# A change to a kernel

A Trainium2 kernel in Tile. Each change is traced through the code before it is run; then its result is given, and at the end why.

## The inputs

From the reference program:

~~~python
D_MODEL = 2048
BATCH = 1
SEQ = 256
DEPTH = 1
CHUNK = 64
Q_BLOCK = 128
EPS = 1e-6
MLA_HEADS = 8
MLA_Q_RANK = 512
MLA_KV_RANK = 512
MLA_NOPE = 128
MLA_ROPE = 64
MLA_V = 128
ROPE_THETA = 10000.0
MLA_WIDTH = MLA_HEADS * MLA_V
GLA_HEADS = 4
GLA_DK = 128
GLA_DV = 256
GLA_GATE_RANK = 16
GLA_GATE_NORMALIZER = 16.0
GLA_KEY = GLA_HEADS * GLA_DK
GLA_VAL = GLA_HEADS * GLA_DV
D_FF = 5632
N_MOD = 9
IN_SPLITS = (MLA_Q_RANK, MLA_KV_RANK, MLA_ROPE,
             GLA_KEY, GLA_KEY, GLA_VAL,
             GLA_GATE_RANK, GLA_VAL,
             D_MODEL, D_MODEL)
D_IN = sum(IN_SPLITS)
kernel_name = 'hybrid_mla_gla_macaron_adaln'
~~~

The reference program's inputs, by name, type and shape:

~~~text
x: float32 [1, 256, 2048]
c: float32 [1, 2048]
positions: int32 [1, 256]
w_ada: float32 [1, 2048, 18432]
b_ada: float32 [1, 18432]
g_ffn1: float32 [1, 2048]
w1_a: float32 [1, 2048, 5632]
w3_a: float32 [1, 2048, 5632]
w2_a: float32 [1, 5632, 2048]
g_mix: float32 [1, 2048]
w_in: float32 [1, 2048, 8272]
g_q_lat: float32 [1, 512]
w_uq: float32 [1, 512, 1536]
g_qn: float32 [1, 128]
g_qr: float32 [1, 64]
g_kv_lat: float32 [1, 512]
w_ukv: float32 [1, 512, 2048]
g_kn: float32 [1, 128]
g_kr: float32 [1, 64]
w_gk_up: float32 [1, 16, 512]
b_gk: float32 [1, 512]
g_gla: float32 [1, 256]
w_proj_a: float32 [1, 1024, 2048]
w_proj_b: float32 [1, 1024, 2048]
w_out: float32 [1, 2048, 2048]
g_ffn2: float32 [1, 2048]
w1_b: float32 [1, 2048, 5632]
w3_b: float32 [1, 2048, 5632]
w2_b: float32 [1, 5632, 2048]
g_final: float32 [1, 2048]
~~~

## The kernel

This version passes the check below. Parts that the changes do not touch are left out, as marked.

~~~python
import math
from contextlib import ExitStack, nullcontext
import numpy as np
import concourse.bass as bass
import concourse.tile as tile
from concourse import mybir
from concourse._compat import with_exitstack
F32 = mybir.dt.float32
F32R = mybir.dt.float32r
I32 = mybir.dt.int32
AF = mybir.ActivationFunctionType
ALU = mybir.AluOpType
AX = mybir.AxisListType
PSUM = bass.MemoryType.PSUM
P = 128
D = 2048
S = 256
TB = 2
KT = D // P
DFF = 5632
NC_FF = DFF // 512
H = 8
EPS = 1e-6
NEG = -3.0e38
MAGIC = 1.5 * 2.0 ** 23
# ... lines 26 to 28 left out
R_GQR, R_GKR, R_GGLA, R_FREQ = 0, 64, 128, 384
NPRO = 6
GROUPS = (1, 5, 10)
STARTS = [sum(GROUPS[:g]) for g in range(len(GROUPS))]
EVERY = [(c, wi) for c in range(NPRO) for wi in range(2)]
FRONT = [[], EVERY[-4:], EVERY[:4]]
def opening_order():
    slots = []
    for gi, (k0, nk) in enumerate(zip(STARTS, GROUPS)):
        by_row = nk - 2 if gi == len(GROUPS) - 1 else nk
        last = FRONT[gi + 1] if gi + 1 < len(GROUPS) else []
        slots += [(gi, *e, k0 + k) for k in range(by_row) for e in FRONT[gi]]
        slots += [(gi, *e, k0 + k) for e in FRONT[gi] for k in range(by_row, nk)]
        slots += [(gi, *e, k0 + k) for e in EVERY if e not in FRONT[gi] + last for k in range(nk)]
        slots += [(gi, *e, k0 + k) for e in last for k in range(nk)]
    return [slots[q:q + 4] for q in range(0, len(slots), 4)]
@with_exitstack
def layer_kernel(ctx: ExitStack, tc: tile.TileContext, a: dict):
    nc = tc.nc
    PE, ACT, DVE, POOL, SP = nc.tensor, nc.scalar, nc.vector, nc.gpsimd, nc.sync
    const = ctx.enter_context(tc.tile_pool(name="const", bufs=1))
    wk = ctx.enter_context(tc.tile_pool(name="wk", bufs=2, reuse_waits="tile"))
    raws = ctx.enter_context(tc.tile_pool(name="raws", bufs=3, reuse_waits="tile"))
    hl = ctx.enter_context(tc.tile_pool(name="hl", bufs=6, reuse_waits="tile"))
    hTp = ctx.enter_context(tc.tile_pool(name="hTp", bufs=1, reuse_waits="tile"))
    psA = ctx.enter_context(tc.tile_pool(name="psA", bufs=2, space=PSUM, reuse_waits="tile"))
    psB = ctx.enter_context(tc.tile_pool(name="psB", bufs=4, space=PSUM, reuse_waits="tile"))
    def bank(name):
        return psB.tile([P, 512], F32, tag="bank", name=name)
    def acc_tile(name):
        return psA.tile([P, TB, 512], F32, tag="acc", name=name)
    def wkA(name):
        return wk.tile([P, 1024], F32, tag="wA", name=name)
    def wkB(name):
        return wk.tile([P, 1024], F32, tag="wB", name=name)
    x_sb = const.tile([P, TB, D], F32, name="x_sb")
    small = const.tile([P, 604], F32, name="small")
    cT, ident, cols, tri, strict, ind = (small[:, 0:16], small[:, 16:144], small[:, 144:346], small[:, 346:474],
                                         small[:, 474:602], small[:, 602:604])
    mhalf = const.tile([P, 16], F32, name="mhalf")
    POOL.memset(mhalf, -0.5)
    mod = const.tile([P, 144], F32, name="mod")
    rows = const.tile([P, 160], F32, name="rows")
    posi = const.tile([P, TB], I32, name="posi")
    ab = [const.tile([P, 2 * KT], F32, name=f"ab{i}") for i in range(3)]
    def rstd_of(dst, ss, n, width):
        t = wk.tile([P, 16], F32, tag="st", name="var", bufs=4)
        DVE.tensor_scalar(t[:, :width], ss, scalar1=1.0 / n, scalar2=EPS, op0=ALU.mult, op1=ALU.add)
        POOL.tensor_tensor(dst, t[:, :width], mhalf[:, :width], op=ALU.pow)
    def load_unit(ap, width=2048, pool=None):
        raw = pool() if pool else raws.tile([P, 2048], F32, tag="raw", name="raw")
        SP.dma_start(raw[:, :width], ap)
        return raw
    last_cast = [None]
    def split_raw(raw, src_cols, n):
        res = []
        per = max(1, (src_cols // n) // 2)
        k = 0
        while k * n < src_cols:
            w = min(per * n, src_cols - k * n)
            wh = hl.tile([P, 1024], F32R, tag="wh", name="wh")
            wl = hl.tile([P, 1024], F32R, tag="wl", name="wl")
            src = raw[:, k * n:k * n + w]
            last_cast[0] = ACT.copy(wh[:, :w], src)
            DVE.tensor_tensor(wl[:, :w], src, wh[:, :w].bitcast(F32), op=ALU.subtract)
            for q in range(w // n):
                res.append((wh[:, q * n:(q + 1) * n], wl[:, q * n:(q + 1) * n]))
            k += w // n
        return res
    def unit_parts(ap, nkt, n):
        return split_raw(load_unit(ap, nkt * n), nkt * n, n)
    def mm3(out, xh, xl, wh, wl, start, stop):
        PE.matmul(out, xh, wh, start=start, stop=False)
        PE.matmul(out, xh, wl, start=False, stop=False)
        PE.matmul(out, xl, wh, start=False, stop=stop)
    rate = [0.0, 0.0]
    def gemm(acc, units, n=512, tbm=None, mid=None, hook=None):
        total = sum(u[1] for u in units)
        tbm = tbm or (0, 0)
        i = 0
        held = []
        def run(tb, parts, i, xs, k0):
            for j, (wh, wl) in enumerate(parts):
                xh, xl = xs(k0 + j, tb)
                out = acc[tb][:, :n] if isinstance(acc, list) else acc[:, tb, :n]
                mm3(out, xh, xl, wh, wl, start=(i + j == 0), stop=(i + j == total - 1))
        for ui, (ap, nkt, k0, xs) in enumerate(units):
            if hook and ui in hook:
                hook[ui]()
            parts = unit_parts(ap, nkt, n)
            if tbm[0] <= ui < tbm[1]:
                held.append((parts, i, xs, k0))
                run(0, *held[-1])
                if ui == tbm[1] - 1:
                    if mid:
                        mid()
                    for h in held:
                        run(1, *h)
            else:
                for j, part in enumerate(parts):
                    if hook and j > 0 and ui + j / nkt in hook:
                        hook[ui + j / nkt]()
                    for tb in range(TB):
                        run(tb, [part], i + j, xs, k0 + j)
            i += nkt
            rate[1] += rate[0]
            while rate[1] >= 1.0:
                fill(1)
                rate[1] -= 1.0
        if hook and len(units) in hook:
            hook[len(units)]()
    ada_q = []
    ada_done = set()
    def ada_unit(c_bc, j, kt, pool=None):
        ada_done.add((j, kt))
        raw = load_unit(a["w_ada"][j, kt], pool=pool)
        dst = mod[:, j * 16 + kt:j * 16 + kt + 1]
        DVE.scalar_tensor_tensor(out=raw, in0=raw, scalar=1.0, in1=c_bc, op0=ALU.mult,
                                 op1=ALU.mult, accum_out=dst)
    def fill(k):
        while k > 0 and ada_q:
            ada_q.pop(0)()
            k -= 1
    def need(j, kt):
        while (j, kt) not in ada_done:
            fill(1)
    def q_ada(c_bc, j):
        for kt in range(KT):
            ada_q.append(lambda kt=kt: ada_unit(c_bc, j, kt))
    warm = []
    pacc = []
    def keep_warm(n):
        for _ in range(n):
            tc.keep_in_program_order(PE.matmul(warm[0], warm[1], warm[1], start=True, stop=True))
    def load_c(pool, first=False):
        c_bc = pool.tile([P, D], F32, tag="cbc", name="c_bc")
        if not first:
            ACT.dma_start(c_bc, a["c"].to_broadcast([P, D]))
            ACT.activation(c_bc, c_bc, AF.Silu)
            return c_bc
        SP.dma_start(small[:, 0:144], a["small"][:, 0:144])
        ones = hl.tile([P, 1024], F32, tag="wh", name="ones")[:, :P]
        POOL.memset(ones, 1.0)
        warm.extend([pacc[0][:, 0, 0:P], ones])
        ACT.activation(mod[:, 0:16], mhalf, AF.Silu)
        sT = wk.tile([P, 16], F32, tag="st", name="silu_c", bufs=4)
        ACT.activation(sT, cT, AF.Silu)
        keep_warm(6)
        for kg in range(4):
            ps = bank("c_ps")
            for k in range(4):
                tc.keep_in_program_order(
                    PE.transpose(ps[:, k * P:(k + 1) * P], sT[:, kg * 4 + k:kg * 4 + k + 1].broadcast_to([P, P]), ident))
            ACT.copy(c_bc[:, kg * 512:(kg + 1) * 512], ps)
        keep_warm(12)
        return c_bc
    def mod_cols(i, lo, hi, c_g):
        sh, sc = 3 * i * 16, (3 * i + 1) * 16
        need(3 * i, hi - 1)
        need(3 * i + 1, hi - 1)
        t = wk.tile([P, 16], F32, tag="st", name="modt", bufs=4)
        w = hi - lo
        DVE.tensor_tensor(ab[i][:, KT + lo:KT + hi], mod[:, sh + lo:sh + hi],
                          cols[:, C_BADA + sh + lo:C_BADA + sh + hi], op=ALU.add)
        DVE.tensor_tensor(t[:, :w], mod[:, sc + lo:sc + hi],
                          cols[:, C_BADA + sc + lo:C_BADA + sc + hi], op=ALU.add)
        DVE.scalar_tensor_tensor(out=ab[i][:, lo:hi], in0=t[:, :w], scalar=1.0,
                                 in1=cols[:, c_g + lo:c_g + hi], op0=ALU.add, op1=ALU.mult)
    def gate_rows(pool, i, scale, name):
        j = 3 * i + 2
        g = pool.tile([P, D], F32, tag="ring", name=name)
        have = set()
        def cols_of(kg):
            if kg not in have:
                have.add(kg)
                need(j, kg * 4 + 3)
                col = wk.tile([P, 16], F32, tag="st", name="gcol", bufs=4)
                k0 = j * 16 + kg * 4
                DVE.tensor_tensor(col[:, 0:4], mod[:, k0:k0 + 4],
                                  cols[:, C_BADA + k0:C_BADA + k0 + 4], op=ALU.add)
                if scale != 1.0:
                    DVE.tensor_scalar(col[:, 0:4], col[:, 0:4], scalar1=scale, scalar2=None, op0=ALU.mult)
                ps = bank("gate_ps")
                PE.transpose(ps[:4, :P], col[:, 0:4], ident)
                row = wk.tile([4, P], F32, tag="grow", name="gate_row", bufs=1)
                ACT.copy(row, ps[:4, :P])
                dst = a["scratch"][i, kg * 512:(kg + 1) * 512]
                POOL.dma_start(dst.rearrange("(k n) -> k n", k=4), row)
                POOL.dma_start(g[:, kg * 512:(kg + 1) * 512],
                               dst.rearrange("(o n) -> o n", o=1).to_broadcast([P, 512]))
            return g[:, kg * 512:(kg + 1) * 512]
        return cols_of
    ss_t = const.tile([P, TB, 4], F32, name="ss_t")
    rs_t = const.tile([P, TB], F32, name="rs_t")
    def sumsq_chunk(tb, n, eng=ACT, early=False):
        j = hl.tile([P, 1024], F32, tag="wl", name="junk") if early else wkA("junk")
        xv, acc = x_sb[:, tb, n * 512:(n + 1) * 512], ss_t[:, tb, n:n + 1]
        if eng is ACT:
            ACT.activation(j[:, :512], xv, AF.Square, accum_out=acc)
        else:
            DVE.scalar_tensor_tensor(out=j[:, :512], in0=xv, scalar=1.0, in1=xv, op0=ALU.mult,
                                     op1=ALU.mult, accum_out=acc)
    def finish_rstd(tb):
        t = wk.tile([P, 16], F32, tag="st", name="ssum", bufs=4)
        DVE.tensor_reduce(t[:, 0:1], ss_t[:, tb, 0:3], axis=AX.X, op=ALU.add)
        DVE.tensor_scalar(t[:, 1:2], t[:, 0:1], scalar1=1.0 / D, scalar2=EPS, op0=ALU.mult, op1=ALU.add)
        DVE.tensor_scalar(t[:, 2:3], ss_t[:, tb, 3:4], scalar1=1.0 / D, scalar2=t[:, 1:2],
                          op0=ALU.mult, op1=ALU.add)
        POOL.tensor_tensor(rs_t[:, tb:tb + 1], t[:, 2:3], mhalf[:, 0:1], op=ALU.pow)
    def new_hT_tb(tb):
        return (hTp.tile([P, KT, P], F32R, tag=f"hTh{tb}", name="hTh"),
                hTp.tile([P, KT, P], F32R, tag=f"hTl{tb}", name="hTl"))
    def next_hT(i):
        hT = []
        def then(tb):
            hT.append(new_hT_tb(tb))
            for kg in range(4):
                with tc.high_priority() if kg == 0 else nullcontext():
                    norm_T(hT, i, tb, kg * 4, 4)
        return hT, then
    def new_hT():
        return [new_hT_tb(tb) for tb in range(TB)]
    def xs_of(hT):
        return lambda k, tb: (hT[tb][0][:, k, :], hT[tb][1][:, k, :])
    def norm_T(hT, i, tb, k0, nk):
        mod_T(hT, i, tb, k0, nk, xn_T(tb, k0, nk))
    last_xn = [None]
    def xn_T(tb, k0, nk, in_order=False):
        w = nk * P
        xn = wkA("xn")
        last_xn[0] = ACT.mul(xn[:, :w], x_sb[:, tb, k0 * P:k0 * P + w], rs_t[:, tb:tb + 1])
        ps = bank("xT")
        for k in range(nk):
            t = PE.transpose(ps[:, k * P:(k + 1) * P], xn[:, k * P:(k + 1) * P], ident)
            if in_order:
                tc.keep_in_program_order(t)
        return ps
    def mod_T(hT, i, tb, k0, nk, ps, early=False):
        w = nk * P
        hf = wkB("hf")
        for k in range(nk):
            kt = k0 + k
            o, s_ = hf[:, k * P:(k + 1) * P], ps[:, k * P:(k + 1) * P]
            if k % 2 == 0 and not early:
                DVE.tensor_scalar(o, s_, scalar1=ab[i][:, kt:kt + 1],
                                  scalar2=ab[i][:, KT + kt:KT + kt + 1], op0=ALU.mult, op1=ALU.add)
            else:
                ACT.activation(o, s_, AF.Identity, scale=ab[i][:, kt:kt + 1],
                               bias=ab[i][:, KT + kt:KT + kt + 1])
        hi = hT[tb][0][:, k0:k0 + nk, :]
        lo = hT[tb][1][:, k0:k0 + nk, :]
        hv = hf[:, :w].rearrange("p (k t) -> p k t", k=nk)
        ACT.copy(hi, hv)
        DVE.tensor_tensor(lo, hv, hi.bitcast(F32), op=ALU.subtract)
    def ffn_act(acc1, acc3):
        s = wkA("silu")
        sv = s.rearrange("p (t n) -> p t n", t=TB)
        ACT.activation(sv, acc1, AF.Silu)
        g = wkB("gact")
        DVE.tensor_tensor(g.rearrange("p (t n) -> p t n", t=TB), acc3, sv, op=ALU.mult)
        return g
    def ffn_gT(g, ring, name):
        gT = ring.tile([P, 2, 4, S], F32R, tag="ring", name=name)
# ... lines 292 to 302 left out
    def resid(acc, g, n, tbs, tail=False, then=None):
        with tc.high_priority() if tail and n == 3 else nullcontext():
            resid_ops(acc, g, n, tbs, tail)
        if tail and n == 3:
            for tb in tbs:
                then(tb)
    def resid_ops(acc, g, n, tbs, tail):
        nt = len(tbs)
        t = wkA("res")
        tv = t[:, :nt * 512].rearrange("p (t n) -> p t n", t=nt)
        av = acc[tbs[0]].unsqueeze(1) if nt == 1 else acc
        DVE.tensor_tensor(tv, av, g(n).unsqueeze(1).broadcast_to([P, nt, 512]), op=ALU.mult)
        xv = x_sb[:, tbs[0]:tbs[0] + nt, n * 512:(n + 1) * 512]
        DVE.tensor_tensor(xv, xv, tv, op=ALU.add)
        for tb in tbs if tail else ():
            sumsq_chunk(tb, n)
            if n == 3:
                finish_rstd(tb)
    def add_product(units, g, n, tail, then, tbm, hook=None):
        g(n)
        if tail and n == 3:
            y = [bank("y0"), bank("y1")]
            gemm(y, units, tbm=tbm, mid=lambda: resid(y, g, n, [0], True, then))
            resid(y, g, n, [1], True, then)
        else:
            y = acc_tile("y")
            gemm(y, units, hook=hook)
            resid(y, g, n, [0, 1], tail)
    def ffn_down(w2, chunks, gTs, flush, g, tail, after=None, then=None):
        def xs_g(i):
            return lambda k, tb: (gTs[i][:, 0, k, tb * P:(tb + 1) * P],
                                  gTs[i][:, 1, k, tb * P:(tb + 1) * P])
        for n in range(4):
            add_product([(w2[c, n], 4, 0, xs_g(i)) for i, c in enumerate(chunks)], g, n, tail, then,
                        (len(chunks) - 3, len(chunks)), hook={2: flush} if n == 0 else None)
            if after:
                after(n)
    def up_units(w, c, xs):
        return [(w[kg, c], 4, kg * 4, xs) for kg in range(4)]
    def ffn_up(w1, w3, chunks, ring, xs, first=False):
        gTs, late = [], []
        def flush():
            while late:
                gTs.append(ffn_gT(late.pop(0), ring, "gT"))
        for c in chunks:
            a1 = acc_tile("a1")
            gemm(a1, up_units(w1, c, xs), tbm=(0, 3) if first and c == chunks[0] else None)
            flush()
            a3 = acc_tile("a3")
            gemm(a3, up_units(w3, c, xs))
            late.append(ffn_act(a1, a3))
        return gTs, flush
    ADA_END = 5
    RATE = 0.75
    with tc.tile_pool(name="f1", bufs=1, reuse_waits="tile") as f1, \
            tc.tile_pool(name="f1r", bufs=7, reuse_waits="tile") as f1r:
        raws_of = opening_order()
        last_group = len(GROUPS) - 1
        late, gTs, todo, g_of, silu_of, sums = [], [], [], {}, {}, {}
        n_raw = [0]
        def ramp_raw():
            n_raw[0] += 1
            n = n_raw[0]
            ring = (n % 5 in (2, 4) if n < 10 else n % 4 == 0) and not late and not gTs
            return (f1r.tile([P, 2048], F32, tag="ring", name="raw") if ring else
                    raws.tile([P, 2048], F32, tag="raw", name="raw"))
        pacc.extend([acc_tile("pacc"), acc_tile("pacc")])
        c_bc = load_c(f1, True)
        for kt in range(KT):
            for j in (1, 0):
                ada_q.append(lambda kt=kt, j=j: ada_unit(c_bc, j, kt, ramp_raw))
        n_ada = len(ada_q)
        for j in (2, 3, 4, 5):
            q_ada(c_bc, j)
        n_all = len(ada_q)
        fill(1)
        for tb in range(TB):
            SP.dma_start(x_sb[:, tb, :], a["x"][tb])
        fill(1)
        SP.dma_start(small[:, 144:604], a["small"][:, 144:604])
        hT = new_hT()
        xs = xs_of(hT)
        early = (2, 3, 5, 6, 7, 9, 10, 12)
        marks = [(len(early) - 1, early[-1]), (25, n_ada), (len(raws_of), n_ada + ADA_END)]
        def target(r):
            if r < len(early):
                return early[r]
            for (r0, n0), (r1, n1) in zip(marks, marks[1:]):
                if r <= r1:
                    return n0 + (n1 - n0) * (r - r0) // (r1 - r0)
        xnT, hfs, lows = {}, {}, []
        h_rows = [(k, 1) for k in range(6)] + [(k, 2) for k in range(6, KT, 2)]
        def x_block(tb, k0):
            ps = xn_T(tb, k0, 4, True)
            for k in range(4):
                xnT[k0 + k, tb] = ps[:, k * P:(k + 1) * P]
            return ps
        def keep_x(tb, k0, ps):
            ACT.copy(x_sb[:, tb, k0 * P:(k0 + 4) * P], ps)
            for k in range(4):
                xnT.pop((k0 + k, tb))
        def h_tiles(known):
            while h_rows:
                k0, n = h_rows[0]
                if any((j, k) not in (known if n > 1 else ada_done) for j in range(2) for k in range(k0, k0 + n)):
                    return
                h_rows.pop(0)
                mod_cols(0, k0, k0 + n, C_GF1)
                hf = wkB("hf") if k0 else hl.tile([P, 1024], F32, tag="wh", name="hf")
                hf = hf[:, :TB * n * P].rearrange("p (t k n) -> p t k n", t=TB, k=n)
                for k in range(n):
                    scale, bias = ab[0][:, k0 + k:k0 + k + 1], ab[0][:, KT + k0 + k:KT + k0 + k + 1]
                    if (k0 + k, 0) in xnT:
                        for tb in range(TB):
                            with tc.issue_after(last_xn[0].ins):
                                ACT.activation(hf[:, tb, k], xnT[k0 + k, tb], AF.Identity, scale=scale, bias=bias)
                    else:
                        with tc.issue_after(last_cast[0].ins) if n > 1 else nullcontext():
                            ACT.activation(hf[:, :, k], x_sb[:, :, (k0 + k) * P:(k0 + k + 1) * P], AF.Identity,
                                           scale=scale, bias=bias)
                hfs[k0] = hf
                if k0 >= GROUPS[0]:
                    high_tiles(k0, n, hf)
        def high_tiles(k0, n, hf):
            for tb in range(TB):
                ACT.copy(hT[tb][0][:, k0:k0 + n, :], hf[:, tb])
            lows.append((k0, n, hf))
        def low_tiles():
            while lows:
                k0, n, hf = lows.pop(0)
                for tb in range(TB):
                    DVE.tensor_tensor(hT[tb][1][:, k0:k0 + n, :], hf[:, tb],
                                      hT[tb][0][:, k0:k0 + n, :].bitcast(F32), op=ALU.subtract)
        def pieces(acc):
            if isinstance(acc, list):
                return [(acc[tb].unsqueeze(1), slice(tb, tb + 1)) for tb in range(TB)]
            return [(acc, slice(0, TB))]
        def add_up(r, gi, e):
            c, wi = e
            acc = pacc[slot_of[e]]
            if c not in sums:
                sums[c] = [f1r.tile([P, 2, TB, 512], F32, tag="ring", name=f"sum{c}"), set()]
            dst, have = sums[c]
            if wi in have:
                for p, ts in pieces(acc):
                    DVE.tensor_tensor(dst[:, wi, ts], p, dst[:, wi, ts], op=ALU.add)
                return
            have.add(wi)
            def copies():
                for p, ts in pieces(acc):
                    ACT.copy(dst[:, wi, ts], p)
            if gi:
                todo.append((r + 1, copies))
            else:
                copies()
        def silu(c):
            silu_of[c] = wkA("silu")
            ACT.activation(silu_of[c], sums[c][0][:, 0].rearrange("p t n -> p (t n)"), AF.Silu)
        def glu(c):
            g_of[c] = wkB("gact")
            DVE.tensor_tensor(g_of[c], sums[c][0][:, 1].rearrange("p t n -> p (t n)"), silu_of.pop(c), op=ALU.mult)
        def finished(r, gi, e):
            if gi < last_group and e in FRONT[gi + 1] and e in FRONT_OPEN:
                return
            add_up(r, gi, e)
            free_slots.append(slot_of.pop(e))
            if gi == last_group:
                c, wi = e
                todo.append((r + 1, lambda: glu(c) if wi else silu(c)))
                if wi:
                    late.append(c)
                    if c < NPRO - 1:
                        todo.append((r + 3, lambda: gTs.append(ffn_gT(g_of.pop(c), f1r, "gT"))))
        def do_todo(upto):
            with tc.issue_after(last_cast[0].ins):
                for t in [t for t in todo if t[0] <= upto]:
                    todo.remove(t)
                    t[1]()
        def product(r, gi, e, k, weights):
            first = e not in slot_of
            if first:
                slot_of[e] = free_slots.pop(0)
            acc = pacc[slot_of[e]]
            last = k == STARTS[gi] + GROUPS[gi] - 1
            stop = last and not (gi < last_group and e in FRONT[gi + 1] and e in FRONT_OPEN)
            for tb in range(TB):
                out = acc[tb] if isinstance(acc, list) else acc[:, tb, :]
                if gi == 0:
                    PE.matmul(out, hfs[k][:, tb, 0], weights, start=first, stop=stop)
                else:
                    mm3(out, *xs(k, tb), *weights, start=first, stop=stop)
            if last:
                finished(r, gi, e)
        FRONT_OPEN = FRONT[1][1:] + FRONT[2]
        for tb in range(TB):
            for n in range(4):
                sumsq_chunk(tb, n, DVE if n % 2 else ACT, True)
            finish_rstd(tb)
            x_ps = x_block(tb, 0)
            keep_warm(9)
            if tb == 0:
                held = x_ps
        x_blocks = [lambda: keep_x(0, 0, held), lambda: keep_x(1, 0, x_ps)]
        x_blocks += [lambda tb=tb, k0=k0: keep_x(tb, k0, x_block(tb, k0)) for k0 in (4, 8, 12) for tb in range(TB)]
        pacc.append([bank("pacc0"), bank("pacc1")])
        slot_of, free_slots = {}, [0, 1, 2]
        x_again = [lambda tb=tb: SP.dma_start(x_sb[:, tb, :], a["x"][tb]) for tb in range(TB)]
        for r, grp in enumerate(raws_of):
            known = set(ada_done)
            fill(int(target(r)) - (n_all - len(ada_q)))
            if r == 0:
                h_tiles(known)
            raw = ramp_raw()
            SP.dma_start(raw, a["w_open"][r])
            if grp[0][0] == 0:
                weights = [raw[:, q * 512:(q + 1) * 512] for q in range(4)]
            else:
                if grp[0][0] == 1 and len(pacc) < 4:
                    pacc.append([bank("pacc2"), bank("pacc3")])
                    free_slots.insert(0, 3)
                weights = split_raw(raw, 2048, 512)
                do_todo(r)
            if r == 3:
                high_tiles(0, 1, hfs[0])
            low_tiles()
            h_tiles(known)
            assert not h_rows or all(k < h_rows[0][0] for _, _, _, k in grp), (r, grp, h_rows)
            if any(k0 <= k < k0 + n for k0, n, _ in lows for _, _, _, k in grp):
                low_tiles()
            for q, ((gi, c, wi, k), w) in enumerate(zip(grp, weights)):
                product(r, gi, (c, wi), k, w)
                if gi == 0 and x_blocks and q < 3:
                    x_blocks.pop(0)()
            if not h_rows and x_again:
                x_again.pop(0)()
            if grp[-1][0] == last_group and (c, wi) not in FRONT[-1] and 3 in free_slots:
                free_slots.remove(3)
        do_todo(len(raws_of) + 3)
        with tc.issue_after(last_cast[0].ins):
            ACT.dma_start(posi, a["pos"])
            ACT.dma_start(rows[:, 0:128], a["rows"][:, 0:128].to_broadcast([P, 128]))
            ACT.dma_start(rows[:, 128:160], a["freq"].to_broadcast([P, 32]))
        rate[0] = RATE
        g_row = gate_rows(f1r, 0, 0.5, "ga1")
        ffn_down(a["w2_a"], list(range(NPRO)), gTs, lambda: gTs.append(ffn_gT(g_of.pop(NPRO - 1), f1r, "gT")), g_row, False)
        chunks = range(NPRO, NC_FF)
        gTs, flush = ffn_up(a["w1_a"], a["w3_a"], chunks, f1r, xs)
        mod_cols(1, 0, 16, C_GMX)
        hT, then = next_hT(1)
        ffn_down(a["w2_a"], list(chunks), gTs, flush, g_row, True, after=lambda n: fill(1000 if n == 2 else 0),
                 then=then)
        rate[0] = 0.0
    xs = xs_of(hT)
    def parts_T(dst_hi, dst_lo, src):
        ACT.copy(dst_hi, src)
        DVE.tensor_tensor(dst_lo, src, dst_hi.bitcast(F32), op=ALU.subtract)
    def v3(t, n=512):
        return t.rearrange("p (t n) -> p t n", t=TB)[:, :, :n]
    win = a["w_in"]
    def in_units(i):
        return [(win[kg, i], 4, kg * 4, xs) for kg in range(4)]
    I_KV, I_GA, I_GO, I_H, I_GB = 0, 1, 5, 7, 11
    with tc.tile_pool(name="mx", bufs=1, reuse_waits="tile") as mx:
        m_sb = mx.tile([P, TB, D], F32, name="m_sb")
        oT = lambda name: (mx.tile([P, 8, S], F32R, tag="oTh", name=name + "h"),
                           mx.tile([P, 8, S], F32R, tag="oTl", name=name + "l"))
        with tc.tile_pool(name="mla", bufs=1, reuse_waits="tile") as ml:
            posf = ml.tile([P, TB], F32, name="posf")
            DVE.tensor_copy(posf, posi)
            scr = wkA("scr")
            part = lambda i: scr[:, i * 64:(i + 1) * 64]
            ang = part(0)
            for tb in range(TB):
                DVE.tensor_scalar(ang[:, tb * 32:(tb + 1) * 32], rows[:, 128:160],
                                  scalar1=posf[:, tb:tb + 1], scalar2=None, op0=ALU.mult)
            a1r = ml.tile([P, 64], F32R, name="a1r")
# ... lines 579 to 581 left out
            turn, tx, tr = part(2), part(3), part(4)
            def frac(dst, src):
                DVE.tensor_scalar(tr, src, scalar1=MAGIC, scalar2=None, op0=ALU.add)
                DVE.tensor_scalar(tr, tr, scalar1=-MAGIC, scalar2=None, op0=ALU.add)
                DVE.tensor_tensor(dst, src, tr, op=ALU.subtract)
            terms = [(a1r.bitcast(F32), j) for j in (4, 3)] + [(a2, j) for j in (3, 2)]
            terms += [(a2, 1), (a1r.bitcast(F32), 2), (a2, 0), (a1r.bitcast(F32), 1),
                      (a1r.bitcast(F32), 0)]
            for i, (src, j) in enumerate(terms):
# ... lines 591 to 595 left out
                else:
                    DVE.tensor_tensor(turn, turn, tx, op=ALU.add)
            frac(turn, turn)
            tbv = lambda t: t.rearrange("p (t f) -> p t f", t=TB)
            sn, cs, nsn = tbv(part(5)), tbv(part(6)), tbv(part(7))
            def sin_of(dst):
                DVE.tensor_scalar(tx, turn, scalar1=2.0 * math.pi, scalar2=3.1415925,
                                  op0=ALU.mult, op1=ALU.min)
                DVE.tensor_scalar(tx, tx, scalar1=-3.1415925, scalar2=None, op0=ALU.max)
                ACT.activation(dst.rearrange("p t f -> p (t f)"), tx, AF.Sin)
            sin_of(sn)
            DVE.tensor_scalar(turn, turn, scalar1=0.25, scalar2=None, op0=ALU.add)
            frac(turn, turn)
            sin_of(cs)
            DVE.tensor_scalar(nsn, sn, scalar1=-1.0, scalar2=None, op0=ALU.mult)
            scale = 192.0 ** -0.5
            gq = part(8)
            DVE.tensor_scalar(gq, rows[:, 0:64], scalar1=scale, scalar2=None, op0=ALU.mult)
            tabs = []
            for g in (gq, rows[:, 64:128]):
                ta = ml.tile([P, TB, 64], F32, name=f"ta{len(tabs)}")
                tb_ = ml.tile([P, TB, 64], F32, name=f"tb{len(tabs)}")
# ... lines 618 to 624 left out
            gqk = ml.tile([P, 1], F32, name="gqk")
            DVE.scalar_tensor_tensor(out=gqk, in0=cols[:, C_GQN:C_GQN + 1], scalar=scale,
                                     in1=cols[:, C_GKN:C_GKN + 1], op0=ALU.mult, op1=ALU.mult)
            def latent(parts, c_g, name):
                junk = wkA("junk")
                ss = wk.tile([P, 16], F32, tag="st", name="lss", bufs=4)
                rs = ml.tile([P, TB], F32, tag="lrs", name="lrs", bufs=2)
                jv = junk.rearrange("p (t n) -> p t n", t=TB)
                shape = lambda t, v: t.rearrange("p (e d) -> p e d", e=2) if len(v.shape) == 3 else t
                for tb in range(TB):
                    ACT.activation(shape(jv[:, tb], parts[tb]), parts[tb], AF.Square,
                                   accum_out=ss[:, tb:tb + 1])
                rstd_of(rs, ss[:, :TB], 512, TB)
                ln = wkB("ln")
# ... lines 639 to 642 left out
                hi = ml.tile([P, 4, S], F32R, name=name + "h")
                lo = ml.tile([P, 4, S], F32R, name=name + "l")
                def finish():
                    for kk in range(2):
                        ps = bank("lat_ps")
                        for k in range(2):
                            for tb in range(TB):
                                c0 = tb * 512 + (kk * 2 + k) * P
                                PE.transpose(ps[:, k * S + tb * P:k * S + (tb + 1) * P],
                                             ln[:, c0:c0 + P], ident)
                        lf = wkA("lf")
                        for k in range(2):
                            kt = kk * 2 + k
# ... lines 656 to 659 left out
                        parts_T(hi[:, kk * 2:kk * 2 + 2, :], lo[:, kk * 2:kk * 2 + 2, :], lv)
                return finish, lambda k, tb: (hi[:, k, tb * P:(tb + 1) * P], lo[:, k, tb * P:(tb + 1) * P])
            acc = acc_tile("lat")
            gemm(acc, in_units(I_KV), tbm=(0, 3))
            kv_done, ckv = latent([acc[:, tb] for tb in range(TB)], C_GKV, "ckv")
            accs = [acc_tile("qc0"), acc_tile("qc1")]
            for u in range(8):
                if u == 2:
                    kv_done()
                for j, (wh, wl) in enumerate(unit_parts(a["w_qc"][u], 2, 592)):
                    k = u * 2 + j
                    for tb in range(TB):
# ... lines 672 to 675 left out
            q_done, cq = latent([accs[tb][:, :, 0:256] for tb in range(TB)], C_GQL, "cq")
            def rope(dst, src, tab, nh):
                ta, tbb = tab
                t1 = wkA("rp1")[:, :TB * nh * 64].rearrange("p (t h d) -> p t h d", t=TB, h=nh)
                t2 = wkB("rp2")[:, :TB * nh * 64].rearrange("p (t h d) -> p t h d", t=TB, h=nh)
                bc = lambda t, s: t[:, :, s].unsqueeze(2).broadcast_to([P, TB, nh, s.stop - s.start])
                DVE.tensor_tensor(t1, src, bc(ta, slice(0, 64)), op=ALU.mult)
                DVE.tensor_tensor(t2[:, :, :, 0:32], src[:, :, :, 32:64], bc(tbb, slice(0, 32)), op=ALU.mult)
                DVE.tensor_tensor(t2[:, :, :, 32:64], src[:, :, :, 0:32], bc(tbb, slice(32, 64)), op=ALU.mult)
                DVE.tensor_tensor(dst, t1, t2, op=ALU.add)
            glr = mx.tile([P, TB, 16], F32, name="glr")
            junk = wkA("junk")
            kss = wk.tile([P, 16], F32, tag="st", name="kss", bufs=4)
            krs = ml.tile([P, TB], F32, name="krs")
# ... lines 690 to 700 left out
            kpeT = ml.tile([P, S], F32, name="kpeT")
            qpT = ml.tile([P, 2, S], F32, name="qpT")
            POOL.memset(kpeT[64:P], 0.0)
            POOL.memset(qpT[64:P], 0.0)
            def kpe_done():
                ps = bank("kpe_ps")
                for tb in range(TB):
                    PE.transpose(ps[:64, tb * P:(tb + 1) * P], kpe[:, tb, 0, :], ident)
                ACT.copy(kpeT[0:64], ps[:64, :S])
            def gate_a(n, hook):
                acc = acc_tile("ga")
                gemm(acc, in_units(I_GA + n), hook=hook)
                ACT.activation(m_sb[:, :, n * 512:(n + 1) * 512], acc, AF.Sigmoid)
            oa = oT("oa")
            def mla_pair(hp, k_hook):
# ... lines 716 to 723 left out
                kss = wk.tile([P, 16], F32, tag="st", name="kss", bufs=4)
                DVE.tensor_reduce(kss[:, 0:4], sk[:, :512].rearrange("p (g d) -> p g d", g=4),
                                  axis=AX.X, op=ALU.add)
                krs = ml.tile([P, 4], F32, tag="krs2", name="krs2", bufs=2)
# ... lines 728 to 730 left out
                vv = ml.tile([P, TB, 2, 128], F32, tag="vv", name="vv")
# ... lines 732 to 737 left out
                def queries(hook):
# ... lines 739 to 743 left out
                    qss = wk.tile([P, 16], F32, tag="st", name="qss", bufs=4)
# ... lines 745 to 751 left out
                    qrs = ml.tile([P, 8], F32, tag="qrs", name="qrs", bufs=2)
                    rstd_of(qrs[:, 0:4], qss[:, 0:4], 128, 4)
                    rstd_of(qrs[:, 4:8], qss[:, 4:8], 64, 4)
                    qx = ml.tile([P, 1024], F32, tag="qx", name="qx")
# ... lines 756 to 764 left out
                def tr(name, src, w):
                    ps = bank(name)
                    for h in range(2):
                        for tb in range(TB):
                            PE.transpose(ps[:w, h * S + tb * P:h * S + (tb + 1) * P],
                                         src[:, tb, h, :], ident)
                    return ps
                flat = lambda t: t.rearrange("p h t -> p (h t)")
                def keys_T():
                    st["k"] = ml.tile([P, 2, S], F32, tag="kT", name="kT")
                    ACT.copy(flat(st["k"]), tr("kT_ps", kn, P))
                def queries_T():
                    st["q"] = ml.tile([P, 2, S], F32, tag="qT", name="qT")
                    ACT.mul(flat(st["q"]), tr("qT_ps", st["qn"], P), gqk)
                    ACT.copy(flat(qpT[0:64]), tr("qpT_ps", st["qp0"], 64)[:64, :])
                def scores():
                    st["p"] = []
                    for qb in range(2):
                        L = P * (qb + 1)
# ... lines 784 to 791 left out
                        mxs = wk.tile([P, 16], F32, tag="st", name="mxs", bufs=4)
                        DVE.tensor_reduce(mxs[:, 0:2], sv, axis=AX.X, op=ALU.max)
                        DVE.tensor_scalar(mxs[:, 0:2], mxs[:, 0:2], scalar1=-1.0, scalar2=None, op0=ALU.mult)
                        pr = ml.tile([P, 2, L], F32, tag=f"pr{qb}", name="pr")
# ... lines 796 to 802 left out
                def probs_T():
                    p0, p1 = st["p"]
                    st["pT"] = []
                    for h in range(2):
                        ps = bank("pT_ps")
                        PE.transpose(ps[:, 0:128], p0[:, h, 0:128], ident)
                        PE.transpose(ps[:, 128:256], p1[:, h, 0:128], ident)
                        PE.transpose(ps[:, 256:384], p1[:, h, 128:256], ident)
                        pT = wkA("pT")
                        ACT.copy(pT[:, :384], ps[:, :384])
                        st["pT"].append(pT)
                def outputs():
                    for h in range(2):
                        pT = st["pT"][h]
                        po = bank("o_ps")
                        PE.matmul(po[:, 0:S], vv[:, 0, h, :], pT[:, 0:S], start=True, stop=False)
                        PE.matmul(po[:, P:S], vv[:, 1, h, :], pT[:, S:384], start=False, stop=True)
                        parts_T(oa[0][:, hp * 2 + h, :], oa[1][:, hp * 2 + h, :], po[:, :S])
# ... lines 821 to 829 left out
        def o_xs(o):
            return lambda k, tb: (o[0][:, k, tb * P:(tb + 1) * P], o[1][:, k, tb * P:(tb + 1) * P])
# ... lines 832 to 837 left out
        with tc.tile_pool(name="late", bufs=1, reuse_waits="tile") as lt, ExitStack() as ctx2:
# ... lines 839 to 843 left out
            with tc.tile_pool(name="gla", bufs=1, reuse_waits="tile") as gl:
                ggla = gl.tile([P, 256], F32, name="ggla")
                ACT.dma_start(ggla, a["rows"][:, 128:384].to_broadcast([P, 256]))
                wgk = gl.tile([17, 512], F32, name="wgk")
                ACT.dma_start(wgk, a["w_gk"])
                glrT = gl.tile([17, S], F32, name="glrT")
# ... lines 850 to 854 left out
                la = gl.tile([P, TB, 512], F32, name="la")
# ... lines 856 to 864 left out
                dec = gl.tile([P, 16], F32, name="dec")
# ... lines 866 to 871 left out
                G = {}
                def out_gate(i, hook):
                    go = acc_tile("go")
                    gemm(go, in_units(I_GO + i), hook=hook)
                    G[i] = gl.tile([P, TB, 2, 256], F32, tag="G", name="G")
                    ACT.activation(G[i].rearrange("p t h d -> p t (h d)"), go, AF.Silu)
                    Gv = G[i].rearrange("p t h d -> p (t h) d")
                    DVE.tensor_tensor(Gv, Gv, ggla.unsqueeze(1).broadcast_to([P, 4, 256]), op=ALU.mult)
                def gla_head(h, hook):
# ... lines 881 to 894 left out
                    qd = gl.tile([P, TB, P], F32, tag="qd", name="qd")
                    kd = gl.tile([P, TB, P], F32, tag="kd", name="kd")
                    ke = gl.tile([P, TB, P], F32, tag="ke", name="ke")
                    vg = gl.tile([P, TB, 256], F32, tag="vg", name="vg")
# ... lines 899 to 903 left out
                    at = gl.tile([P, TB, P], F32, tag="at", name="at")
                    POOL.memset(at, 0.0)
                    qkT = gl.tile([P, 512], F32, tag="qkT", name="qkT")
                    st = gl.tile([P, 3, 256], F32, tag="st3", name="st3")
# ... lines 908 to 924 left out
                    def scores():
                        ps = bank("at_ps")
                        for tb in range(TB):
                            PE.matmul(ps[:, tb * P:(tb + 1) * P], qkT[:, S + tb * P:S + (tb + 1) * P],
                                      qkT[:, tb * P:(tb + 1) * P], start=True, stop=True)
                        for tb in range(TB):
                            DVE.copy_predicated(at[:, tb], tri.bitcast(I32), ps[:, tb * P:(tb + 1) * P])
                    out = {}
                    def outputs():
# ... lines 934 to 943 left out
                        gss = wk.tile([P, 16], F32, tag="st", name="gss", bufs=4)
                        grs = gl.tile([P, TB], F32, tag="grs", name="grs", bufs=2)
# ... lines 946 to 957 left out
                    def outputs_T():
                        on = out["on"]
                        ps = bank("ob_ps")
                        for k in range(2):
                            for tb in range(TB):
                                PE.transpose(ps[:, k * S + tb * P:k * S + (tb + 1) * P],
                                             on[:, tb * 256 + k * P:tb * 256 + (k + 1) * P], ident)
                        parts_T(ob[0][:, h * 2:h * 2 + 2, :], ob[1][:, h * 2:h * 2 + 2, :],
                                ps.rearrange("p (k t) -> p k t", k=2))
# ... lines 967 to 971 left out
                def gate_b(n, hook=None):
                    acc = acc_tile("gb")
                    gemm(acc, in_units(I_GB + n), hook=hook)
                    sb = wkB("sb")
                    ACT.activation(v3(sb), acc, AF.Sigmoid)
                    return sb
                def proj_b(n, sb):
                    acc = acc_tile("pb")
                    gemm(acc, [(a["w_proj_b"][kg, n], 4, kg * 4, o_xs(ob)) for kg in range(2)])
                    DVE.tensor_tensor(v3(sb), acc, v3(sb), op=ALU.mult)
                    mv = m_sb[:, :, n * 512:(n + 1) * 512]
                    DVE.tensor_tensor(mv, mv, v3(sb), op=ALU.add)
# ... lines 984 to 990 left out
            def merge_T(kg):
                for tb in range(TB):
                    ps = bank("mT_ps")
                    for k in range(4):
                        PE.transpose(ps[:, k * P:(k + 1) * P],
                                     m_sb[:, tb, (kg * 4 + k) * P:(kg * 4 + k + 1) * P], ident)
                    parts_T(mT[tb][0][:, kg * 4:kg * 4 + 4, :], mT[tb][1][:, kg * 4:kg * 4 + 4, :],
                            ps.rearrange("p (k t) -> p k t", k=4))
# ... lines 999 to 1003 left out
            lt2 = ctx2.enter_context(tc.tile_pool(name="late2", bufs=1, reuse_waits="tile"))
# ... lines 1005 to 1013 left out
    with tc.tile_pool(name="f2", bufs=1, reuse_waits="tile") as f2, \
            tc.tile_pool(name="f2r", bufs=7, reuse_waits="tile") as f2r:
        xs = xs_of(hT)
        c_bc = load_c(f2)
        q_ada(c_bc, 8)
        rate[0], rate[1] = 0.5, -4.0
        gTs, flush = ffn_up(a["w1_b"], a["w3_b"], range(6), f2r, xs, True)
# ... lines 1021 to 1024 left out
        gTs, flush = ffn_up(a["w1_b"], a["w3_b"], chunks, f2r, xs)
        gfin = f2.tile([P, D], F32, tag="cbc", name="gfin")
        ACT.dma_start(gfin, a["g_final"].to_broadcast([P, D]))
        def scale_g(n):
            if n < 3:
                for tb in range(TB):
                    xv = x_sb[:, tb, n * 512:(n + 1) * 512]
                    DVE.tensor_tensor(xv, xv, gfin[:, n * 512:(n + 1) * 512], op=ALU.mult)
        def finish(tb):
            r = rs_t[:, tb:tb + 1]
            part = lambda n: x_sb[:, tb, n * 512:(n + 1) * 512]
            DVE.scalar_tensor_tensor(out=part(3), in0=part(3), scalar=r, in1=gfin[:, 1536:2048],
                                     op0=ALU.mult, op1=ALU.mult)
            SP.dma_start(a["out"][tb, :, 1536:2048], part(3))
            ACT.mul(part(0), part(0), r)
            ACT.dma_start(a["out"][tb, :, 0:512], part(0))
            DVE.tensor_scalar(part(2), part(2), scalar1=r, scalar2=None, op0=ALU.mult)
            SP.dma_start(a["out"][tb, :, 1024:1536], part(2))
            ACT.mul(part(1), part(1), r)
            ACT.dma_start(a["out"][tb, :, 512:1024], part(1))
        ffn_down(a["w2_b"], list(chunks), gTs, flush, g_row, True, after=scale_g, then=finish)
def _units(w):
    K, N = w.shape
    return np.ascontiguousarray(
        w.reshape(K // 512, 4, 128, N // 512, 512).transpose(0, 3, 2, 1, 4)
    ).reshape(K // 512, N // 512, 128, 2048)
def _cols(v):
    return v.reshape(-1, 128).T
# ... lines 1053 to 1088 left out
def kernel(**inputs):
# ... lines 1090 to 1093 left out
    aps = {k: nc.dram_tensor(f"in_{k}", v.shape, mybir.dt.from_np(v.dtype), kind="ExternalInput").ap()
           for k, v in arrays.items()}
    aps["out"] = nc.dram_tensor("out", (TB, P, D), F32, kind="ExternalOutput").ap()
    aps["scratch"] = nc.dram_tensor("scratch", (3, D), F32).ap()
# ... lines 1098 to 1102 left out
~~~

## The check

Each version is built for the chip and then run in the instruction-level simulator with its race detector on. The run must end, and the outputs must be finite and agree with the reference within bounds. A version can fail by a data race, a semaphore race, a deadlock, NaN or inf, wrong values, a read of memory that it has not written, or a refusal by the build. The simulator fills memory that was never written with NaN and refuses most reads of bytes that still belong to an earlier tile. Tile gives a tile its slot at its first write; tiles of one tag take their slots in the order in which the code first writes them, while other ready work may be reordered; a deadlock over slots is found when the kernel is built.

## Change 1, to the kernel above

~~~diff
--- before.py
+++ after.py
@@ -48,7 +48,7 @@
     PE, ACT, DVE, POOL, SP = nc.tensor, nc.scalar, nc.vector, nc.gpsimd, nc.sync
     const = ctx.enter_context(tc.tile_pool(name="const", bufs=1))
     wk = ctx.enter_context(tc.tile_pool(name="wk", bufs=2, reuse_waits="tile"))
-    raws = ctx.enter_context(tc.tile_pool(name="raws", bufs=3, reuse_waits="tile"))
+    raws = ctx.enter_context(tc.tile_pool(name="raws", bufs=4, reuse_waits="tile"))
     hl = ctx.enter_context(tc.tile_pool(name="hl", bufs=6, reuse_waits="tile"))
     hTp = ctx.enter_context(tc.tile_pool(name="hTp", bufs=1, reuse_waits="tile"))
     psA = ctx.enter_context(tc.tile_pool(name="psA", bufs=2, space=PSUM, reuse_waits="tile"))
@@ -87,7 +87,7 @@
         while k * n < src_cols:
             w = min(per * n, src_cols - k * n)
             wh = hl.tile([P, 1024], F32R, tag="wh", name="wh")
-            wl = hl.tile([P, 1024], F32R, tag="wl", name="wl")
+            wl = hl.tile([P, 1024], F32R, tag="wl", name="wl", bufs=5)
             src = raw[:, k * n:k * n + w]
             last_cast[0] = ACT.copy(wh[:, :w], src)
             DVE.tensor_tensor(wl[:, :w], src, wh[:, :w].bitcast(F32), op=ALU.subtract)
@@ -138,13 +138,14 @@
         if hook and len(units) in hook:
             hook[len(units)]()
     ada_q = []
+    last_ada = [None]
     ada_done = set()
     def ada_unit(c_bc, j, kt, pool=None):
         ada_done.add((j, kt))
         raw = load_unit(a["w_ada"][j, kt], pool=pool)
         dst = mod[:, j * 16 + kt:j * 16 + kt + 1]
-        DVE.scalar_tensor_tensor(out=raw, in0=raw, scalar=1.0, in1=c_bc, op0=ALU.mult,
-                                 op1=ALU.mult, accum_out=dst)
+        last_ada[0] = DVE.scalar_tensor_tensor(out=raw, in0=raw, scalar=1.0, in1=c_bc, op0=ALU.mult,
+                                               op1=ALU.mult, accum_out=dst)
     def fill(k):
         while k > 0 and ada_q:
             ada_q.pop(0)()
@@ -221,13 +222,18 @@
     ss_t = const.tile([P, TB, 4], F32, name="ss_t")
     rs_t = const.tile([P, TB], F32, name="rs_t")
     def sumsq_chunk(tb, n, eng=ACT, early=False):
-        j = hl.tile([P, 1024], F32, tag="wl", name="junk") if early else wkA("junk")
+        j = hl.tile([P, 1024], F32, tag="wl", name="junk", bufs=5) if early else wkA("junk")
         xv, acc = x_sb[:, tb, n * 512:(n + 1) * 512], ss_t[:, tb, n:n + 1]
         if eng is ACT:
             ACT.activation(j[:, :512], xv, AF.Square, accum_out=acc)
         else:
             DVE.scalar_tensor_tensor(out=j[:, :512], in0=xv, scalar=1.0, in1=xv, op0=ALU.mult,
                                      op1=ALU.mult, accum_out=acc)
+    def early_rstd():
+        t = wk.tile([P, 16], F32, tag="st", name="ssum", bufs=4)
+        DVE.tensor_reduce(t[:, 0:TB], ss_t, axis=AX.X, op=ALU.add)
+        DVE.tensor_scalar(t[:, TB:2 * TB], t[:, 0:TB], scalar1=1.0 / D, scalar2=EPS, op0=ALU.mult, op1=ALU.add)
+        return POOL.tensor_tensor(rs_t, t[:, TB:2 * TB], mhalf[:, 0:TB], op=ALU.pow)
     def finish_rstd(tb):
         t = wk.tile([P, 16], F32, tag="st", name="ssum", bufs=4)
         DVE.tensor_reduce(t[:, 0:1], ss_t[:, tb, 0:3], axis=AX.X, op=ALU.add)
@@ -360,10 +366,10 @@
         last_group = len(GROUPS) - 1
         late, gTs, todo, g_of, silu_of, sums = [], [], [], {}, {}, {}
         n_raw = [0]
-        def ramp_raw():
+        def ramp_raw(ring=None):
             n_raw[0] += 1
-            n = n_raw[0]
-            ring = (n % 5 in (2, 4) if n < 10 else n % 4 == 0) and not late and not gTs
+            if ring is None:
+                ring = n_raw[0] % 5 == 0 and n_raw[0] > 15 and not late and not gTs
             return (f1r.tile([P, 2048], F32, tag="ring", name="raw") if ring else
                     raws.tile([P, 2048], F32, tag="raw", name="raw"))
         pacc.extend([acc_tile("pacc"), acc_tile("pacc")])
@@ -375,11 +381,8 @@
         for j in (2, 3, 4, 5):
             q_ada(c_bc, j)
         n_all = len(ada_q)
-        fill(1)
         for tb in range(TB):
             SP.dma_start(x_sb[:, tb, :], a["x"][tb])
-        fill(1)
-        SP.dma_start(small[:, 144:604], a["small"][:, 144:604])
         hT = new_hT()
         xs = xs_of(hT)
         early = (2, 3, 5, 6, 7, 9, 10, 12)
@@ -391,6 +394,7 @@
                 if r <= r1:
                     return n0 + (n1 - n0) * (r - r0) // (r1 - r0)
         xnT, hfs, lows = {}, {}, []
+        first_hf = [None]
         h_rows = [(k, 1) for k in range(6)] + [(k, 2) for k in range(6, KT, 2)]
         def x_block(tb, k0):
             ps = xn_T(tb, k0, 4, True)
@@ -415,7 +419,7 @@
                     if (k0 + k, 0) in xnT:
                         for tb in range(TB):
                             with tc.issue_after(last_xn[0].ins):
-                                ACT.activation(hf[:, tb, k], xnT[k0 + k, tb], AF.Identity, scale=scale, bias=bias)
+                                first_hf[0] = ACT.activation(hf[:, tb, k], xnT[k0 + k, tb], AF.Identity, scale=scale, bias=bias)
                     else:
                         with tc.issue_after(last_cast[0].ins) if n > 1 else nullcontext():
                             ACT.activation(hf[:, :, k], x_sb[:, :, (k0 + k) * P:(k0 + k + 1) * P], AF.Identity,
@@ -496,14 +500,20 @@
         FRONT_OPEN = FRONT[1][1:] + FRONT[2]
         for tb in range(TB):
             for n in range(4):
-                sumsq_chunk(tb, n, DVE if n % 2 else ACT, True)
-            finish_rstd(tb)
-            x_ps = x_block(tb, 0)
-            keep_warm(9)
-            if tb == 0:
-                held = x_ps
-        x_blocks = [lambda: keep_x(0, 0, held), lambda: keep_x(1, 0, x_ps)]
-        x_blocks += [lambda tb=tb, k0=k0: keep_x(tb, k0, x_block(tb, k0)) for k0 in (4, 8, 12) for tb in range(TB)]
+                sumsq_chunk(tb, n, ACT if n == 3 or tb + n == 3 else DVE, True)
+        pow_ = early_rstd()
+        fill(1)
+        tc.add_manual_dep(last_ada[0].ins, pow_.ins.name,
+                          mybir.DependencyInfo(mybir.DependencyClass.Sync, mybir.DependencyReason.SCHED_ONLY),
+                          reason="GpSimd first: it waits while VectorE reads two operands from SBUF")
+        fill(1)
+        SP.dma_start(small[:, 144:604], a["small"][:, 144:604])
+        first = [(k0, tb, x_block(tb, k0)) for k0 in (0, 4) for tb in range(TB)]
+        for k0, tb, ps in first[2:]:
+            keep_x(tb, k0, ps)
+        keep_warm(6)
+        x_blocks = [lambda: keep_x(0, 0, first[0][2]), lambda: keep_x(1, 0, first[1][2])]
+        x_blocks += [lambda tb=tb, k0=k0: keep_x(tb, k0, x_block(tb, k0)) for k0 in (8, 12) for tb in range(TB)]
         pacc.append([bank("pacc0"), bank("pacc1")])
         slot_of, free_slots = {}, [0, 1, 2]
         x_again = [lambda tb=tb: SP.dma_start(x_sb[:, tb, :], a["x"][tb]) for tb in range(TB)]
@@ -512,7 +522,7 @@
             fill(int(target(r)) - (n_all - len(ada_q)))
             if r == 0:
                 h_tiles(known)
-            raw = ramp_raw()
+            raw = ramp_raw(True if grp[0][0] == 0 else None)
             SP.dma_start(raw, a["w_open"][r])
             if grp[0][0] == 0:
                 weights = [raw[:, q * 512:(q + 1) * 512] for q in range(4)]
@@ -532,7 +542,8 @@
             for q, ((gi, c, wi, k), w) in enumerate(zip(grp, weights)):
                 product(r, gi, (c, wi), k, w)
                 if gi == 0 and x_blocks and q < 3:
-                    x_blocks.pop(0)()
+                    with tc.issue_after(first_hf[0].ins):
+                        x_blocks.pop(0)()
             if not h_rows and x_again:
                 x_again.pop(0)()
             if grp[-1][0] == last_group and (c, wi) not in FRONT[-1] and 3 in free_slots:
~~~

### Trace

1. Hunks in order:
 - `raws` goes from bufs 3 to 4, +8192 bytes per partition.
 - `wl` in `split_raw` gets `bufs=5` in place of the pool's 6, -4096 bytes.
 - `last_ada` records the DVE instruction of `ada_unit`.
 - The early `junk` also takes `wl` with `bufs=5`; `early_rstd` is new and writes `rs_t` for both row blocks.
 - `ramp_raw` takes an optional `ring` and has a new default rule.
 - The two `fill(1)` calls and the second `small` load move later.
 - `first_hf` records an ACT instruction.
 - The sums of squares are redistributed between ACT and DVE, and a manual dependency joins `pow_` and the first ada product.
 - Four x blocks are transposed up front; six entries remain in `x_blocks`.
 - Group-0 weights use the `ring` tag, and x blocks are issued after `first_hf`.

2. Early statistics. `early_rstd` reduces `ss_t` [P,2,4] along X into `t[:, 0:2]`, writes `t[:, 2:4]`, and POOL raises those to the power `mhalf[:, 0:2]`. All eight `ss_t` columns are written by the two loops before it. Every operand is SBUF and the op is the same pow that `finish_rstd` already runs on POOL, so POOL is legal here. The later `rs_t[:, tb:tb + 1]` reads have a writer; this place closes.

3. Manual dependency. Could it form a cycle? After `pow_ = early_rstd()`, `fill(1)` sets `last_ada[0]` to the product for (1,0). That product needs `c_bc` and its raw, not `rs_t`; the pow needs `ss_t` and `mhalf`, not `mod`. In either direction one edge between two otherwise unrelated instructions makes no cycle. `last_ada[0]` is no longer None at that line.

4. Moved `small` load. `cT` and `ident` lie in columns 0:144, loaded in `load_c`. `cols` starts at 144; its first reader is `mod_cols` in `h_tiles` at r = 0, after the moved load. Closed.

5. `first_hf[0].ins` at r = 0. Two fills give (1,0) and (0,0); `target(0)` is 2, so none is added. `h_tiles` takes k0 = 0, and `(0,0)` is in `xnT` because only the k0 = 4 blocks were popped. `first_hf[0]` is therefore set before the first `x_blocks.pop`. For k0 = 1, at r = 2, `xnT` rows 0..3 are gone and `x_sb` holds the transposed block.

6. PSUM banks at the opening. Do four x blocks plus `pacc0` and `pacc1` fit four banks? The x blocks take all four; `keep_x` on the two k0 = 4 blocks frees two. `pacc0` and `pacc1` are first written at r = 0, q = 2, after entries q = 0 and q = 1 also released the k0 = 0 banks. The blocks at 8 and 12 rotate in the remaining two. They end at r = 1, q = 2, and `pacc2`/`pacc3` begin at r = 3. Closed.

7. `ring`, 7 slots. The order is raw0, sum0, sum1, raw1, sum2, sum3, raw2, sum4. The eighth takes raw0's slot, whose readers are the four products of r = 0. Those need no later ring tile. Later raws release their slot at once. Closed.

8. Does five `wl` suffice? For n = 512 and 2048 columns, `per = max(1, (src_cols // n) // 2)` is 2, so each unit makes two `wh` and two `wl` tiles. In `gemm`, a `tbm` range of three units does `held.append(...)`, `run(0, *held[-1])`, and only at `ui == tbm[1] - 1` does `run(1, *h)`. In code order six `wl` are live: A0,A1,B0,B1,C0,C1. With five slots C1's first write needs A0 released, and A0's last reader is `run(1)` of the first held unit.

9. Can reordering rescue it where the accumulator is one tile? For `lat`, `gemm(acc, in_units(I_KV), tbm=(0, 3))` has no `mid`. Its `acc` tile is already first written by `run(0)`, and the tb = 1 products of A do not need C1. They are ready work and may go ahead, releasing A0. No cycle is forced there; the `first` call in the last FFN is the same.

10. The same question for `add_product` with `tail and n == 3`. Here `y = [bank("y0"), bank("y1")]` are two tiles of tag `bank`, and `mid=lambda: resid(y, g, n, [0], True, then)`. For the second `ffn_down` of the first FFN, chunks are 6..10, so `tbm` is (2,5): three units, six `wl`. `then` comes from `next_hT(1)` and calls `norm_T`, which calls `xn_T`, which does `ps = bank("xT")` and writes it by transposes.

11. First writes of tag `bank` in code order: y0 (`run(0)`), four xT tiles (inside `mid`), then y1 (`run(1)`). Creation order does not matter, because a tile gets its slot at its first write. So y1's first write may not pass the xT writes.

12. Following the waits:
 - C1's write waits for A0's release.
 - A0's release waits for `run(1)` of the first held unit, whose first matmul is the first write of y1.
 - y1's first write waits behind the xT tiles' first writes.
 - The xT transposes read `xn`, from `x_sb` and `rs_t`; `finish_rstd(0)` needs `sumsq_chunk(0, 3)`, which needs `resid_ops` to read y0.
 - y0 is complete only after `run(0)` of the last unit, whose final two parts read C1.

 The chain returns to C1. No priority choice opens it: each link is a data dependency, a slot release or the per-tag first-write order. Six slots let C1 be written without A0's release, so the former version has no such link.

13. Could C1 find a free slot? All earlier `wl` of the tag have been written before it. The five newest before C1 are A0..C0, all still awaiting `run(1)`, so no slot is free. The tile is 1024 wide and w is 1024 for both halves, so there are indeed two tiles per unit.

14. Space, in the first FFN:
 - const 20576 (padded to 32 bytes); wk 8192 + 8192 + 256 + 512 = 17152.
 - raws 32768; hl 24576 + 20480 = 45056; hTp 32768; f1 8192; f1r 57344.
 - Sum 213856.

 The Trainium skill's SBUF page gives about 208 KiB usable (212992) after the DMA scratch, so this is 864 over that figure. The former sum is 209760. The MLA phase cannot be totalled because lines are left out, and `kernel`, where the builder is made, is partly left out. The exact limit is not printed, so a space refusal stays possible rather than proven.

15. Weighing: the opening's moved reads and bank rotation close. The space total is a real second risk that hangs on an unseen limit. The cycle of step 12 rests on printed lines and holds on every schedule: five `wl` slots against three held units of two tiles, with y1 ordered behind the xT banks. The expected outcome is that the build finds a slot deadlock around the end of the first FFN.

Verdict before the run: it deadlocks (chance of passing: 12 in 100).

### Result

The version was refused by the build.

~~~text
ValueError: Not enough space for pool "f1r" with 56 kb per partition, max_allocated=0 in MemoryType.SB. There was 55 kb per partition left
  Pool allocated at kernel.py:364
  line 1110, in kernel: layer_kernel(tc, aps)
~~~

## Trying a fix

Step 14 found this overrun: its sum is too large, so `f1r` asks for 56 kb where 55 kb is left. Tag `wh` must give up one 4096-byte tile. Five slots per tag also call for at most two held units in `gemm`, four tiles.

~~~diff
--- before.py
+++ after.py
@@ -50,5 +50,5 @@
     wk = ctx.enter_context(tc.tile_pool(name="wk", bufs=2, reuse_waits="tile"))
     raws = ctx.enter_context(tc.tile_pool(name="raws", bufs=4, reuse_waits="tile"))
-    hl = ctx.enter_context(tc.tile_pool(name="hl", bufs=6, reuse_waits="tile"))
+    hl = ctx.enter_context(tc.tile_pool(name="hl", bufs=5, reuse_waits="tile"))
     hTp = ctx.enter_context(tc.tile_pool(name="hTp", bufs=1, reuse_waits="tile"))
     psA = ctx.enter_context(tc.tile_pool(name="psA", bufs=2, space=PSUM, reuse_waits="tile"))
@@ -106,4 +106,5 @@
         total = sum(u[1] for u in units)
         tbm = tbm or (0, 0)
+        tbm = (max(tbm[0], tbm[1] - 2), tbm[1])
         i = 0
         held = []
~~~

`raws` and `hl` now take 32768 + 40960 = 73728 bytes, as before the change, so the first FFN returns to 209760 and the later phases gain nothing either. Holding only the last two units keeps four `wh` and four `wl` live, below five, at every `tbm` caller. The remaining risk is a left-out caller that holds more weights or needs row block 1 late, and a race in the new opening. Chance of passing: 80 in 100.

The patched version passed the check.

The run confirms that the pools fit and that no deadlock or race follows in the check; the patched version was not run on a chip. It cures the fault and keeps `raws` at four. "must give up" is too strong: any tag that gives up the missing bytes would do. "call for at most two held units" is unproven, since no run tested that line alone. It gives up a `wh` slot and the third unit's deferral.

## Why change 1 failed

All SBUF pools open together must fit the usable part of a partition. The Trainium skill's SBUF page gives about 208 KiB, 212992 bytes, on trn2.

Before the change the first FFN needed 209760 bytes, with about 3 KiB to spare. The fourth `raws` tile adds 8192 and the fifth-slot limit on `wl` returns 4096. That net 4096 is more than the spare room.

On a chip. The build refuses this version, so no program exists and nothing reaches a chip.

The trace in hindsight. Step 14 had the right total and called the refusal "possible rather than proven". Step 15 ranked a slot deadlock above it. The skill page's figure already pointed to a refusal, and the unequal exchange was visible in the first two hunks. Step 15 also did not ask whether a kernel whose pools do not fit gets as far as a slot wait.

Step 11 is false. With `tbm` at (2,5), units 0 and 1 are not held, and their branch `for tb in range(TB)` writes both tiles. So y1 is first written in unit 0, before the xT tiles of `mid`. In step 12 the third link falls, and so does the second link's claim that the first matmul of `run(1)` is the first write of y1. The tb = 1 products of A have their slot and can go ahead, as step 9 allows for `lat`. That cycle is therefore not forced, and the claims that no priority choice opens it (step 12) and that it holds on every schedule (step 15) are false too. No run tested it: the failing version stopped at the space check, and the patched version holds only two units.

To carry over. When a change adds a buffer to an SBUF pool, even if another tag gives some bytes back, add up all pools open together in bytes per partition against about 208 KiB on trn2. If the sum is over, rank the refusal first.
